# A change to a kernel

A Trainium2 kernel in raw Bass. Each change is traced through the code before it is run; then its result is given, and at the end why.

## The inputs

From the reference program:

~~~python
D_MODEL = 1024
BATCH = 1
SEQ = 512
DEPTH = 1
CTX_LEN = 256
GRID_W = 64
D_F = D_MODEL // 2
N_FG = 4
FG = D_F // N_FG
D_M = D_MODEL // 2
N_H = 4
DH = D_M // N_H
CHUNK = 64
CONV_K = 3
N_GATE_KINDS = 4
FORGET_BIAS_LO = 3.0
FORGET_BIAS_HI = 6.0
N_BRANCH = 2
N_EXPERTS = 16
CAP_FACTOR = 2
D_FF_E = D_MODEL
EPS = 1e-6
OFF_F = 0
OFF_QK = OFF_F + D_F
OFF_V = OFF_QK + 2 * D_M
OFF_O = OFF_V + D_M
OFF_G = OFF_O + D_M
OFF_BR = OFF_G + N_GATE_KINDS * N_H
IN_COLS = OFF_BR + N_BRANCH * D_MODEL
MEM_LEN = 256
CONV_DIM = 512
CONV_WIDTH = 31
FOX_HEADS = 8
FOX_HEAD_DIM = 64
FOX_DIM = FOX_HEADS * FOX_HEAD_DIM
Q_BLOCK = 128
XA_HEADS = 4
XA_HEAD_DIM = 128
XA_DIM = XA_HEADS * XA_HEAD_DIM
N_GROUPS = 4
EXPERTS_PER_GROUP = 4
N_EXPERTS_2 = N_GROUPS * EXPERTS_PER_GROUP
TOP_K = 2
EXPERT_FF = 256
SPLITS = (2 * CONV_DIM, FOX_DIM, FOX_DIM, FOX_DIM, FOX_HEADS, D_MODEL, D_MODEL)
IN_COLS_2 = sum(SPLITS)
_drawn_inputs = setup_inputs
def setup_inputs(seed=0):
    out = dict(first_inputs(seed))
    for name, value in second_inputs(seed + 1).items():
        if name != "x":
            out[name + "_2"] = value
    return out
def setup_inputs(seed=0):
    import zlib
    import numpy as np
    out = dict(_drawn_inputs(seed))
    spreads = {}
    factors = {'ctx': 2.721,
     'c_ctx': 2.727,
     'g_norm1': 3.52,
     'g_norm2': 3.233,
     'conv_dw_b_2': 3.342,
     'conv_ln_b_2': 4.357,
     'router_group_b_2': 4.934,
     'router_expert_b_2': 3.768}
    for name, (base, spread) in spreads.items():
        noise = np.random.default_rng([zlib.crc32(name.encode()), seed]).standard_normal(out[name].shape)
        drawn = base * np.exp(spread * noise) if base else spread * noise
        out[name] = __import__('jax').numpy.asarray(drawn.astype(out[name].dtype))
    for name, factor in factors.items():
        out[name] = (out[name] * factor).astype(out[name].dtype)
    return out
~~~

## The kernel

This version passes the check below. Parts that the changes do not touch are left out, as marked.

~~~python
from contextlib import ExitStack
import numpy as np
import concourse.bass as bass
from concourse import mybir
from concourse.alu_op_type import AluOpType as ALU
ACT = mybir.ActivationFunctionType
F32 = mybir.dt.float32
F32R = mybir.dt.float32r
AX_X = mybir.AxisListType.X
P = 128
T = 512
TC = 256
D = 1024
KD = D // P
TT = T // P
# ... lines 16 to 22 left out
QK_SCALE = float(P) ** -0.5
# ... lines 24 to 31 left out
NG, EPG = 4, 4
# ... lines 33 to 35 left out
BLK = 32
GROUP_STEP = 4
EXPERT_STEP = 11
NQUAD = -(-((2 * T + E2 * (BLK - 1)) // BLK) // 4)
NSLOT = 4
LATE = (NQUAD - 2, NQUAD - 1)
# ... lines 42 to 64 left out
QUARTER_EV = {name: sum({"plain": 8, "gate": 11, "residual": 0, "linear": 8}[kind] for _, kind in UNITS[:i]) for i, (name, _) in enumerate(UNITS)}
QUARTER_ADD = {name: sum({"plain": 6, "gate": 3, "residual": 14, "linear": 3}[kind] for _, kind in UNITS[:i]) for i, (name, _) in enumerate(UNITS)}
# ... lines 67 to 71 left out
    return 14 * SEVEN_OF[name] + 2 * SEVEN.index(which) + half + 1
def norm_out(name, k):
    return (KD + 1) * NORMS[name] + k + 2
PRODUCT_STAGES = [
    ("cT_mm", 4), ("xT_mm", 8), ("vec_mm", 1), ("k_mm", 8), ("v_mm", 2), ("gate_mm", 1), ("rows_mm", 1),
    ("q_mm", 4), ("tokg_mm", 1), ("kc_mm", 2), ("o_mm", 4), ("C0_mm", 4), ("Z_mm", 4), ("fu_mm", 4), ("mT_mm", 4),
# ... lines 78 to 84 stand in the diff
    ("n2_in", 8), ("n2_root", 1), ("km_ev", 4), ("vm_ev", 2), ("htok_ev", 8), ("hu_ready", 8), ("glu_ev", 4), ("v2_ev", 4),
    ("q2_ev", 4), ("k2_ev", 3), ("ln_part", 1), ("k2c_ev", 1), ("ln_sq", 4), ("ln_part2", 1), ("ln_std", 1), ("c_ready", 4), ("gc_s", 2), ("xa_in", 8),
# ... lines 87 to 93 stand in the diff
CONST = {"ident": 0, "ones": 128, "s_le_j": 256, "s_ge_j": 384, "future": 512, "dft": 640, "iota": 896, "pick": 960, "fold": 962, "desc": 982, "column": 986, "first": 990, "thresh": 994, "both_norms": 1010, "final_norm": 1011, "eps2": 1012, "column_row": 1013, "token_id": 1017}
NCONST = 1021
def constant_tables():
    i, j = np.arange(P)[:, None], np.arange(P)[None, :]
    table = np.zeros((P, NCONST))
    table[:, 0:128] = i == j
# ... lines 100 to 111 left out
    table[:, 986:990] = NQUAD * other
    table[:, 990:994] = EPG * other
    table[:, 994:1010] = BLK * np.arange(T // BLK)[None, :]
# ... lines 115 to 118 left out
    table[:, 1013:1017] = BLK * NQUAD * other
# ... lines 120 to 122 left out
    norm = float(T * P) ** -0.5
    dft = np.concatenate([np.cos(angle), -np.sin(angle)], axis=0) * norm
    dft[T // 2] = np.where(np.arange(T) % 2 == 0, norm, -norm)
    return table.astype(np.float32), dft.astype(np.float32)
def build(nc, A, out):
    with ExitStack() as ctx:
        def sb(name, *shape):
            return ctx.enter_context(nc.sbuf_tensor(name, list(shape), F32))
        sems = {}
        def sem(name):
            name = next((shared for shared, stages in SHARED.items() if name in stages), name)
            if name not in sems:
                sems[name] = ctx.enter_context(nc.semaphore(name))
            return sems[name]
        def reached(name, value):
            return sem(name), value + next((stages[name] for stages in SHARED.values() if name in stages), 0)
# ... lines 139 to 151 left out
        R7 = area("R7", 4104)
        SM = area("SM", 3072)
# ... lines 154 to 161 left out
        Mrow = sb("Mrow", 36, T)
        tokg = sb("tokg", P, 368)
        rowsB = sb("rowsB", 16, T)
        small = sb("small", P, 64)
        I32 = mybir.dt.int32
        block_expert = ctx.enter_context(nc.sbuf_tensor("block_expert", [1, 4 * NQUAD], I32))
# ... lines 168 to 173 stand in the diff
            return a.bitcast(F32)
        ident = const[:, 0:128]
        ones = const[:, 128:256]
        masks2 = const[:, 256:512].rearrange("p (d j) -> p d j", d=2)
        fold = const[:, CONST["fold"]:CONST["fold"] + 20]
        thin_gates = SM[:, 2048:2048 + T + TC]
# ... lines 180 to 184 left out
        PS = [ctx.enter_context(nc.psum_tensor(f"bank{i}", [P, 512], F32)) for i in range(8)]
# ... lines 186 to 193 left out
        rstd = R7[:, 0:768]
# ... lines 195 to 204 left out
        kcT = R7[:, 0:1024].rearrange("p (k t) -> p k t", k=KH)
        Vc = R7[:, 1024:2056].rearrange("p (t h d) -> p t h d", t=2, h=NH)
        kw = R7[:, 2056:4104].rearrange("p (t e h d) -> p t e h d", t=2, e=2, h=NH)
# ... lines 208 to 227 left out
        merged = R7[:, 0:4096].rearrange("p (k t) -> p k t", k=KD)
# ... lines 229 to 265 left out
        selc = R7[:, 0:512].rearrange("p (t e s) -> p t e s", t=TT, e=2)
        gc = R7[:, 512:1024].rearrange("p (t e s) -> p t e s", t=TT, e=2)
        hid = R7[:, 1024:2048].rearrange("p (e n) -> p e n", e=2)
        GT = R7[:, 2048:2560]
        ypair = R7[:, 2560:3584]
# ... lines 271 to 273 left out
        hu = R7[:, 0:4096].rearrange("p (k t) -> p k t", k=KD)
        both_sq = R14[:, :].rearrange("p (a k t) -> p a k t", a=2, k=KD)
        r_both, std_both, std_final, r_final = (SM[:, 1024 + T * i:1024 + T * (i + 1)] for i in range(4))
        ln_sq = R7[:, 1536:3584].rearrange("p (k t) -> p k t", k=KH)
        ln_part = R7[:, 3584:4096]
# ... lines 279 to 289 left out
        zero8 = R7[0:FOX_H, 0:T]
        rt = {}
        c = 0
        for name, dims in (("log", (TT, 20)), ("gmax", (TT,)), ("gpre", (TT, 4)), ("gexp", (TT, 4)), ("key", (TT, 4)), ("top", (TT,)),
                           ("gsel", (TT, 4)), ("mix", (TT, 4, 4)), ("esel", (TT, 4)), ("emax", (TT,)), ("d", (TT, 4)), ("p", (TT, 4)),
                           ("m1", (TT, 4)), ("d2", (TT, 4)), ("m2", (TT, 4)), ("chosen", (TT, 4, 4)), ("zero", (E2,)), ("gsum", (TT,)), ("pg", (TT,)),
                           ("psum", (TT,)), ("comb", (TT, 4, 4)), ("pos", (TT, 4, 4)), ("hit", (TT, 4, 4))):
            n = int(np.prod(dims))
            a = R7[:, c:c + n]
            if name == "chosen":
                chosen_rows = R7[:, c:c + n + E2]
# ... lines 301 to 307 left out
        over = R7[:, 1024:1280].rearrange("p (e n) -> p e n", e=E2)
        begun = R7[0:1, 1280:1280 + 4 * NQUAD * E2].rearrange("p (b e) -> p b e", b=4 * NQUAD)
        nblk, ends, before, first_block = (R7[:, 2048 + E2 * i:2048 + E2 * (i + 1)] for i in range(4))
        shifts, shift = (R7[:, 2128 + NG * i:2128 + NG * (i + 1)] for i in range(2))
        room = R7[:, 2136:2137]
        expert_row = R7[0:1, 2144:2144 + 4 * NQUAD]
        expert_prev = R7[0:1, 2192:2192 + 4 * NQUAD]
        pos8 = R7[:, 2240:2248]
        pos2 = pos8.rearrange("p (a t) -> p a t", a=2)
# ... lines 317 to 342 left out
        PTx = R7[:, 0:4096].rearrange("p (h m q) -> p h m q", h=4, m=2)
# ... lines 344 to 347 left out
        column, first, thresh = (const[:, CONST[n]:CONST[n] + k] for n, k in (("column", NG), ("first", NSLOT), ("thresh", T // BLK)))
        column_row = const[:, CONST["column_row"]:CONST["column_row"] + NSLOT]
        token_id = const[:, CONST["token_id"]:CONST["token_id"] + TT]
        row_hits, row_other = (SM[:, 2048 + T * i:2048 + T * (i + 1)].rearrange("p (t s) -> p t s", t=TT) for i in range(2))
        pos_in = tokg[:, 240:240 + 2 * TT * NSLOT].rearrange("p (a t c) -> p a t c", a=2, c=NSLOT)
        first_rows = R7[:, 3072:3072 + T].rearrange("p (t s) -> p t s", t=TT)
        second_rows = R7[:, 3584:3584 + T].rearrange("p (t s) -> p t s", t=TT)
        desc = const[:, CONST["desc"]:CONST["desc"] + 4].unsqueeze(1).broadcast_to([P, TT, 4])
# ... lines 356 to 359 left out
        rows_in = [a[:, D * i:D * (i + 1)] for a, n in ((R5, 2), (h_flat[:, 4096:6144], 2), (x_flat, 4), (R6, 4)) for i in range(n)]
        sgb = R7[:, 0:FF]
        hb = R7[:, FF:2 * FF]
        hbT = R7[:, 2 * FF:3 * FF].rearrange("p (i s) -> p i s", i=2)
        ybuf = [R7[:, 1024 * (a + 1):1024 * (a + 2)] for a in range(2)]
# ... lines 365 to 368 left out
        row_zeros = C0[:, :, :, :].rearrange("p a b c -> p (a b c)")[:, 0:D]
        x_sq = SM[:, 1024:3072].rearrange("p (t n) -> p t n", t=TT)
        x_ss = tokg[:, 40:48]
        x_ss4, x_std4, x_rstd4 = (tokg[:, 48 + TT * i:48 + TT * (i + 1)] for i in range(3))
        y_in = [a.rearrange("p (t d) -> p t d", t=TT) for a in (x_flat, R6[:, :])]
        late_hits = [R7[:, 3072 + T * i:3072 + T * (i + 1)].rearrange("p (t s) -> p t s", t=TT) for i in range(2)]
        late_other = SM[:, 2048 + T:2048 + 2 * T].rearrange("p (t s) -> p t s", t=TT)
        late_rows = [SM[:, 2048 + T * i:2048 + T * (i + 1)] for i in range(2)]
# ... lines 377 to 417 left out
        SEVEN_BANKS = {name: ((4, 5, 6, 7), (0, 1, 2, 3))[name[-1] == "1"] for name, kind in UNITS if kind != "plain"}
# ... lines 419 to 478 left out
        NMS = len(moe_slots)
# ... lines 480 to 488 left out
        block = ctx.enter_context(nc.Block())
        @block.sync
        def _(sp):
# ... lines 492 to 519 left out
            for n, (name, src, free, value) in enumerate(W):
# ... lines 521 to 526 left out
            def expert_slot(pair, i):
# ... lines 528 to 532 left out
                src = A[name][0].rearrange(rows, e=2, p=P)[:, bass.ds(pair, 1), e, 4 * half:4 * half + 4, :]
                place, landed, _ = moe_slots[i % NMS]
                sp.dma_start(place.rearrange("p (q k n) -> p q k n", q=1, k=4), src).then_inc(landed, 16)
# ... lines 536 to 556 left out
            for n, (name, src, free, value) in enumerate(W2):
# ... lines 558 to 574 left out
            def block_of_step(q, i):
                n = NQUAD * i + q
                return (bass.ds(sp.value_load(block_expert[0:1, n:n + 1], min_val=0, max_val=E2 - 1), 1),
                        sp.value_load(expert_change[0:1, n:n + 1], min_val=0, max_val=1))
            for n in range(len(W2) - NSLOT, len(W2)):
                name, free, value = W2[n][0], W2[n][2], W2[n][3]
                sp.wait_ge(*reached(free, value))
# ... lines 582 to 591 left out
            sp.dma_start(g_out, A["norm_final_g_2"].rearrange("(a n) -> a n", a=1).broadcast_to([P, D])).then_inc(sem("g_out_in"), 16)
            sp.wait_ge(*reached("block_tables", 1))
# ... lines 594 to 602 left out
            for q in range(1, NQUAD + 1):
                ago = here
                if q < NQUAD:
# ... lines 606 to 640 left out
        def wide_sum(pe, name, part_bank, bank):
# ... lines 642 to 647 left out
            nc.tensor.matmul(bank[:, :], pick[:, 0:1].broadcast_to([P, P]), sum_parts, start=True, stop=True).then_inc(sem("rms_fold"), 1)
# ... lines 649 to 656 left out
        def _(act):
            act.dma_start(const[:, :], A["consts"]).then_inc(sem("const_in"), 16)
            act.dma_start(c_tok, A["ctx"].rearrange("b (t p) d -> p (b t) d", p=P)).then_inc(sem("ctx_in"), 16)
# ... lines 660 to 678 left out
            def thin_copy(stage, dst, bank):
                act.wait_ge(sem("thin_mm"), stage)
                act.activation(dst, bank, ACT.Copy).then_inc(sem("thin_ev"), 1)
# ... lines 682 to 711 left out
            for j in range(4):
                act.wait_ge(sem("conv_q"), 9 * (j + 1))
                act.activation(qT[:, j, :], acc[:, j % 2, :], ACT.Silu).then_inc(sem("q_silu"), 1)
            for j in range(4):
                act.wait_ge(*reached("o_mm", j + 1))
                act.activation(oT[:, j, :], PS[j][:, :], ACT.Sigmoid).then_inc(sem("o_ev"), 1)
# ... lines 718 to 724 stand in the diff
                act.activation(Z[:, t, :, :], PS[4 + t][:, :].rearrange("p (g n) -> p g n", g=NH), ACT.Copy).then_inc(sem("Z_ev"), 1)
            for g in range(4):
                act.wait_ge(*reached("fu_mm", g + 1))
                act.activation(fuT[:, g, :], PS[g][:, :], ACT.Copy).then_inc(sem("fu_ev"), 1)
            def quarter_copies(name):
                dst = quarters(plain_out[name])
# ... lines 731 to 1005 left out
            def x_squares(j):
                half, t = j // TT, j % TT
                act.wait_ge(*reached("xtok_v", j + 1))
                if half:
                    act.wait_ge(*reached("x_sq", t + 1))
                act.activation(x_sq[:, t, :], x_tok2[:, t, 512 * half:512 * half + 512], ACT.Square, accum_out=x_ss[:, j:j + 1]).then_inc(sem("x_sq"), 1)
# ... lines 1012 to 1017 left out
            act.wait_ge(*reached("x_ss", 1))
            act.activation(x_std4, x_ss4, ACT.Sqrt, bias=small[:, 40:41], scale=1.0 / D).then_inc(sem("x_root"), 1)
            act.activation(small[:, 42:43], small[:, 40:41], ACT.Exp)
            def h_row(t):
                act.activation(h2_stage[:, t, :].rearrange("p (k q) -> p k q", k=KD), x_tok2[:, t, :].rearrange("p (q k) -> p k q", k=KD), ACT.Copy, scale=x_rstd4[:, t:t + 1]).then_inc(sem("h_rows"), 1)
            def write_row(t):
                act.wait_ge(*reached("h_rows", t + 1))
                act.dma_start(h_rows[P * t:P * (t + 1), :], h2_stage[:, t, :]).then_inc(sem("h_written"), 16)
            act.wait_ge(*reached("x_inverse", 1))
            act.wait_ge(*reached("xtok_v", 2 * TT))
            h_row(0)
            act.wait_ge(sem("g_v"), GROUP_STEP)
# ... lines 1030 to 1032 left out
            act.wait_ge(sem("g_v"), EXPERT_STEP)
# ... lines 1034 to 1041 left out
                if q:
                    act.wait_ge(sem("q_hid"), q)
                act.activation(sgb, PS[2 + q % 2][:, 0:FF], ACT.Silu).then_inc(sem("b_silu"), 1)
            def hidden_turned(q):
                act.wait_ge(sem("q_turn_h"), q + 1)
                if q:
                    act.wait_ge(sem("down_halves"), 2 * q)
# ... lines 1049 to 1064 stand in the diff
                silu(q)
                if q:
                    y_out(q - 1)
            hidden_turned(NQUAD - 1)
            y_out(NQUAD - 1)
            act.activation(small[:, 43:44], small[:, 40:41], ACT.Sqrt)
            for t in range(TT):
                act.wait_ge(*reached("out_sum", 2 * TT + 2 * t + 2))
# ... lines 1073 to 1076 left out
        def _(dve):
# ... lines 1078 to 1249 left out
            nc.vector.reduce_max(mend, a_r[:, T:T + TC], AX_X).then_inc(sem("rows_v"), 1)
# ... lines 1251 to 1447 left out
            nc.vector.memset(R7[:, 0:3584], 0.0).then_inc(sem("r_zero"), 1)
# ... lines 1449 to 1453 left out
            nc.vector.tensor_tensor(logit, lg, n2_rstd.unsqueeze(2).broadcast_to([P, TT, NE]), ALU.mult).then_inc(sem("aff_v"), 1)
            dve.wait_ge(*reached("aff_v", 2))
            nc.vector.tensor_tensor(logit, logit, shift_logit.unsqueeze(1).broadcast_to([P, TT, NE]), ALU.add).then_inc(sem("aff_v"), 1)
            dve.wait_ge(*reached("aff_v", 3))
            nc.vector.reduce_max(lmax, logit, AX_X).then_inc(sem("aff_v"), 1)
            dve.wait_ge(*reached("aff_v", 4))
            nc.vector.tensor_tensor(logit, logit, lmax.unsqueeze(2).broadcast_to([P, TT, NE]), ALU.subtract).then_inc(sem("aff_v"), 1)
            dve.wait_ge(sem("aff_s"), 1)
            nc.vector.reduce_sum(lsum, logit, AX_X).then_inc(sem("aff_v"), 1)
# ... lines 1463 to 1465 left out
            nc.vector.tensor_tensor(aff[:, :, 0:NE], logit, linv.unsqueeze(2).broadcast_to([P, TT, NE]), ALU.mult).then_inc(sem("aff_v"), 1)
# ... lines 1467 to 1491 left out
            nc.vector.tensor_tensor(wsmall[:, :, 40:60], wsmall[:, :, 40:60], v("moe", 0, KD).unsqueeze(2).broadcast_to([P, KD, 20]), ALU.mult).then_inc(sem("router_w"), 1)
            def pick_slots(pair):
                nc.vector.tensor_tensor(selc, iota.unsqueeze(1).unsqueeze(1).broadcast_to([P, TT, 2, CAP]),
                                        slot_t[:, :, bass.ds(pair * 2, 2)].unsqueeze(3).broadcast_to([P, TT, 2, CAP]), ALU.is_equal).then_inc(sem("sel_v"), 1)
            def weigh_slots(pair):
                nc.vector.tensor_tensor(gc, selc, aff[:, :, bass.ds(pair * 2, 2)].unsqueeze(3).broadcast_to([P, TT, 2, CAP]), ALU.mult).then_inc(sem("gc_v"), 1)
# ... lines 1498 to 1598 left out
            def weigh_scores(hp, blocks):
                for i in blocks:
                    for e in range(2):
# ... lines 1602 to 1614 left out
                        nc.vector.tensor_reduce(nmax[:, n:n + 1], L, AX_X, ALU.max, negate=True).then_inc(sem("L_v"), 1)
# ... lines 1616 to 1690 left out
            def maxima(h):
                dve.wait_ge(sem("xS_mm"), h + 1)
                for i in range(2):
                    nc.vector.tensor_reduce(xmax[:, h, 2 * i:2 * i + 2], PS[S_BANKS[h][i]][:, :].rearrange("p (i m) -> p i m", i=2), AX_X, ALU.max,
# ... lines 1695 to 1721 left out
            def x_turned_whole(j):
                half, t = j // TT, j % TT
                dve.wait_ge(sem("xtok_mm"), j + 1)
                nc.vector.tensor_copy(x_tok2[:, t, 512 * half:512 * half + 512], PS[4 + t][:, :]).then_inc(sem("xtok_v"), 1)
# ... lines 1726 to 1732 left out
            dve.wait_ge(*reached("x_sq", 2 * TT))
            nc.vector.tensor_tensor(x_ss4, x_ss[:, 0:TT], x_ss[:, TT:2 * TT], ALU.add).then_inc(sem("x_ss"), 1)
            dve.wait_ge(*reached("x_root", 1))
            nc.vector.reciprocal(x_rstd4, x_std4).then_inc(sem("x_inverse"), 1)
            dve.wait_ge(*reached("x_inverse", 1))
            chain = [0]
            def step(ins):
                chain[0] += 1
                ins.then_inc(sem("g_v"), 1)
                dve.wait_ge(sem("g_v"), chain[0])
            def tt(o, a, b, op):
                step(nc.vector.tensor_tensor(o, a, b, op))
            def last4(a):
                return a.unsqueeze(2).broadcast_to([P, TT, 4])
            def first_of(dst, behind):
                step(nc.vector.scalar_tensor_tensor(out=rt["key"], in0=behind, scalar=0.0, in1=desc, op0=ALU.is_equal, op1=ALU.mult))
                step(nc.vector.reduce_max(rt["top"], rt["key"], AX_X))
                tt(dst, desc, last4(rt["top"]), ALU.is_equal)
            def over_groups(a):
                return a.unsqueeze(3).broadcast_to([P, TT, 4, 4])
            def in_groups(a):
                return a.unsqueeze(2).broadcast_to([P, TT, 4, 4])
            nc.vector.memset(zero16, 0.0).then_inc(sem("r_zero"), 1)
            dve.wait_ge(*reached("rl_mm", 1))
            tt(rt["log"], PS[1][:, 0:80].rearrange("p (t n) -> p t n", t=TT), x_rstd4.unsqueeze(2).broadcast_to([P, TT, 20]), ALU.mult)
            tt(rt["log"], rt["log"], PS[1][:, 80:100].unsqueeze(1).broadcast_to([P, TT, 20]), ALU.add)
            gl = rt["log"][:, :, 0:4]
            el = rt["log"][:, :, 4:20].rearrange("p t (g j) -> p t g j", g=NG)
            step(nc.vector.reduce_max(rt["gmax"], gl, AX_X))
            tt(rt["gpre"], gl, last4(rt["gmax"]), ALU.subtract)
            assert chain[0] == GROUP_STEP
            first_of(rt["gsel"], rt["gpre"])
            tt(rt["mix"], el, over_groups(rt["gsel"]), ALU.mult)
            step(nc.vector.reduce_sum(rt["esel"], rt["mix"].rearrange("p t g j -> p t j g"), AX_X))
            step(nc.vector.reduce_max(rt["emax"], rt["esel"], AX_X))
            tt(rt["d"], rt["esel"], last4(rt["emax"]), ALU.subtract)
            assert chain[0] == EXPERT_STEP
            first_of(rt["m1"], rt["d"])
            step(nc.vector.scalar_tensor_tensor(out=rt["d2"], in0=rt["m1"], scalar=-1e30, in1=rt["d"], op0=ALU.mult, op1=ALU.add))
            step(nc.vector.reduce_max(rt["emax"], rt["d2"], AX_X))
            tt(rt["d2"], rt["d2"], last4(rt["emax"]), ALU.subtract)
            first_of(rt["m2"], rt["d2"])
            tt(rt["m1"], rt["m1"], rt["m2"], ALU.add)
            tt(rt["chosen"], over_groups(rt["gsel"]), in_groups(rt["m1"]), ALU.mult)
            dve.sem_inc(sem("chosen"), 1)
            dve.wait_ge(*reached("rank_mm", 1))
            tt(over, thresh.unsqueeze(1).broadcast_to([P, E2, T // BLK]), PS[2][:, 64:64 + E2].unsqueeze(2).broadcast_to([P, E2, T // BLK]), ALU.is_lt)
            step(nc.vector.reduce_sum(nblk, over, AX_X))
            step(nc.vector.tensor_tensor_scan(ends, nblk, zero16, 0.0, ALU.add, ALU.add))
            tt(before, ends, nblk, ALU.subtract)
            tt(shifts, column, before[:, 0:E2:EPG], ALU.subtract)
            step(nc.vector.tensor_tensor_scan(shift, shifts, shifts, 0.0, ALU.max, ALU.max))
            step(nc.vector.tensor_scalar(room, ends[:, E2 - 1:E2], -1.0, float(4 * NQUAD), ALU.mult, ALU.add))
            step(nc.vector.tensor_scalar(shift, shift, room, None, ALU.min))
            tt(first_block.rearrange("p (g j) -> p g j", g=NG), before.rearrange("p (g j) -> p g j", g=NG), shift.unsqueeze(2).broadcast_to([P, NG, EPG]), ALU.add)
            pos = rt["pos"].rearrange("p t g j -> p t (g j)")
            step(nc.vector.scalar_tensor_tensor(out=pos, in0=first_block.unsqueeze(1).broadcast_to([P, TT, E2]), scalar=float(BLK),
# ... lines 1790 to 1799 stand in the diff
            for a, rows in enumerate((first_rows, second_rows)):
                nc.vector.tensor_tensor(rows.rearrange("p t (c r) -> p t c r", c=NSLOT), in_block, pos_in[:, a, :, :].unsqueeze(3).broadcast_to([P, TT, NSLOT, BLK]),
# ... lines 1802 to 1807 stand in the diff
            step(nc.vector.reduce_sum(expert_row, begun, AX_X))
            step(nc.vector.tensor_scalar(expert_row, expert_row, -1.0, None, ALU.add))
            step(nc.vector.tensor_copy(by_column[:, :, 1:NQUAD], expert_row.rearrange("a (c q) -> a c q", c=NSLOT)[:, :, 0:NQUAD - 1]))
            step(nc.vector.tensor_copy(block_expert[:, :], expert_row))
            nc.vector.tensor_tensor(expert_change[:, :], expert_row, expert_prev, ALU.not_equal).then_inc(sem("block_tables"), 1)
            def find_rows(q):
                step(nc.vector.tensor_scalar(late_pos, pos_in, -float(BLK * q), None, ALU.add))
                for a, rows in enumerate((row_hits, row_other)):
                    step(nc.vector.tensor_tensor(rows.rearrange("p t (c r) -> p t c r", c=NSLOT), in_block, late_pos[:, a, :, :].unsqueeze(3).broadcast_to([P, TT, NSLOT, BLK]),
                                                 ALU.is_equal))
                nc.vector.tensor_tensor(row_hits, row_hits, row_other, ALU.add).then_inc(sem("row_hits"), 1)
            def name_rows(q):
                dve.wait_ge(*reached("ids_mm", q))
                nc.vector.tensor_copy(row_ids[:, q:q + 1], PS[4][:, q:q + 1]).then_inc(sem("row_ids"), 1)
            dve.wait_ge(*reached("x_sq", 2 * TT))
            find_rows(1)
            name_rows(1)
            dve.wait_ge(sem("g_s"), 2)
            step(nc.vector.reduce_sum(rt["gsum"], rt["gexp"], AX_X))
            step(nc.vector.reciprocal(rt["pg"], rt["gsum"]))
            tt(rt["p"], rt["p"], rt["m1"], ALU.mult)
            step(nc.vector.reduce_sum(rt["psum"], rt["p"], AX_X))
            step(nc.vector.reciprocal(rt["psum"], rt["psum"]))
            tt(rt["psum"], rt["psum"], rt["pg"], ALU.mult)
            tt(rt["p"], rt["p"], last4(rt["psum"]), ALU.mult)
            tt(rt["comb"], over_groups(rt["gsel"]), in_groups(rt["p"]), ALU.mult)
            for a in range(2):
                hit = rt["hit"].rearrange("p t g j -> p t (g j)")
                tt(hit, pos, pos2[:, a, :].unsqueeze(2).broadcast_to([P, TT, E2]), ALU.is_equal)
                tt(rt["hit"], rt["hit"], rt["comb"], ALU.mult)
                step(nc.vector.reduce_sum(wt2[:, a, :], hit, AX_X))
            def x_turned(q):
                for i in range(2):
# ... lines 1841 to 1843 left out
                    nc.vector.tensor_tensor(xb[q % 2][:, 4 * i:4 * i + 4, :], PS[i][:, :].rearrange("p (k s) -> p k s", k=4),
                                            moe_gain[:, 4 * i:4 * i + 4].unsqueeze(2).broadcast_to([P, 4, P]), ALU.mult).then_inc(sem("q_xb"), 1)
# ... lines 1846 to 1851 left out
            def late_weights(i):
                step(nc.vector.tensor_scalar(late_pos, pos_in, -float(BLK * LATE[i]), None, ALU.add))
                for a, rows in enumerate((late_hits[i], late_other)):
                    step(nc.vector.tensor_tensor(rows.rearrange("p t (c r) -> p t c r", c=NSLOT), in_block, late_pos[:, a, :, :].unsqueeze(3).broadcast_to([P, TT, NSLOT, BLK]),
                                                 ALU.is_equal))
                    tt(rows, rows, wt2[:, a, :].unsqueeze(2).broadcast_to([P, TT, P]), ALU.mult)
# ... lines 1858 to 1872 stand in the diff
                    dve.wait_ge(*reached("late_mm", q - 8))
                    nc.vector.tensor_copy(late_rows[q - 9], PS[4][:, :]).then_inc(sem("late_rows"), 1)
            dve.wait_ge(sem("g_out_in"), 16)
            def add_experts(t):
                for a in range(2):
                    if a == 0:
                        dve.wait_ge(sem(f"y_in{t}"), 16 * 2)
                    else:
                        dve.wait_ge(*reached("out_sum", 2 * t + 1))
                    nc.vector.scalar_tensor_tensor(out=x_tok2[:, t, :], in0=y_in[a][:, t, :], scalar=wt2[:, a, t:t + 1], in1=x_tok2[:, t, :],
                                                   op0=ALU.mult, op1=ALU.add).then_inc(sem("out_sum"), 1)
# ... lines 1884 to 1889 left out
            def add_late(t):
                dve.wait_ge(*reached("out_sum", 2 * t + 2))
                for half in range(2):
                    dst = x_tok2[:, t, 512 * half:512 * (half + 1)]
                    dve.wait_ge(*reached("join_mm", 2 * t + half + 1))
                    nc.vector.tensor_tensor(dst, dst, PS[2 * t + half][:, :], ALU.add).then_inc(sem("out_sum"), 1)
            for t in range(TT):
                add_experts(t)
            for t in range(TT):
                add_late(t)
                if t:
                    scale_out(t - 1)
            scale_out(TT - 1)
        @block.gpsimd
# ... lines 1904 to 1923 stand in the diff
                    nc.gpsimd.indirect_dma_start(y_in[a][:, t, :], None, y_rows, bass.IndirectOffsetOnAxis(ap=token_slot[:, TT * a + t:TT * a + t + 1], axis=0)).then_inc(sem(f"y_in{t}"), 16)
        @block.tensor
        def _(pe):
            freed = {}
            def take(bank, s, value):
                if bank in freed:
                    pe.wait_ge(*freed[bank])
                freed[bank] = reached(s, value)
                return PS[bank]
# ... lines 1933 to 2063 left out
            def thin_sum(dst, parts, tiles, n, copied, bias=None):
                pe.wait_ge(sem("thin_ev"), copied)
# ... lines 2066 to 2069 left out
            pe.wait_ge(sem("zeros_by_pool"), 1)
            pe.wait_ge(sem("wsmall_in"), 80)
            pe.wait_ge(sem("rowb_in"), 64)
            thin_product([(take(6, "thin_ev", 1), slice(0, T)), (take(7, "thin_ev", 2), slice(T, T + TC))], 0)
# ... lines 2074 to 2100 left out
            for r in range(8):
                row = 32 * (r // 4) + r % 4
                ins = nc.tensor.matmul(b[:, 360 + r:361 + r], ident[0:36, row:row + 1].broadcast_to([36, 128]), m0, start=True, stop=True)
# ... lines 2104 to 2162 left out
            def maxima_spread(h):
                for e in range(2):
                    b = take(e, "mb_ev", 2 * h + e + 1)
                    r = 32 * e + h
                    nc.tensor.matmul(b[:, :], ident[0:36, r:r + 1].broadcast_to([36, 128]), Mrow[:, :], start=True, stop=True).then_inc(sem("mb_mm"), 1)
# ... lines 2168 to 2209 left out
            product(b[:, 0:16], [(mods[:, 24 + k, 0:1].broadcast_to([P, P]), wsmall[:, k, 16:32]) for k in range(KD)]).then_inc(sem("shift_mm"), 1)
# ... lines 2211 to 2213 left out
            part, b = take(PART_BANK, "rms_part", WIDE["n2"]), take(6, "thin_ev", 3)
# ... lines 2215 to 2236 left out
            nc.tensor.matmul(take(4, "rms_std", NORMS["n2"] + 1)[:, :], pick[:, 0:1].broadcast_to([P, P]), n2_parts, start=True, stop=True).then_inc(sem("rms_fold"), 1)
# ... lines 2238 to 2269 left out
            for name, value in (("km_ev", 4), ("vm_ev", 2), ("slot_ready", 1), ("rms_std", NORMS["n2"] + 1), ("htok_ev", 8)):
                pe.wait_ge(*reached(name, value))
# ... lines 2272 to 2282 left out
            def expert_weights(pair, i):
# ... lines 2284 to 2286 left out
                place, landed, before = moe_slots[i % NMS]
                pe.wait_ge(landed, pair * (16 * 12 // NMS) + (before + 16 * (i // NMS + 1)))
                return [place[:, 1024 * k:1024 * (k + 1)] for k in range(4)]
# ... lines 2290 to 2376 left out
            for k in range(KD):
# ... lines 2378 to 2384 left out
                if k == 6:
                    pe.wait_ge(sem("rms_part"), WIDE["n3"])
                    nc.tensor.matmul(take(4, "rms_std", NORMS["nf"] + 1)[:, :], both_norms.broadcast_to([P, P]), sum_parts, start=True, stop=True).then_inc(sem("rms_fold"), 1)
                    nc.tensor.matmul(take(6, "rms_std", NORMS["n3"] + 1)[:, :], final_norm.broadcast_to([P, P]), sum_parts, start=True, stop=True).then_inc(sem("rms_fold"), 1)
# ... lines 2389 to 2400 left out
            thin_product([(take(6, "thin_ev", 4), slice(0, T))], 32)
# ... lines 2402 to 2424 left out
            def fold_sums(copied, bank, s_read, value):
                pe.wait_ge(*reached(copied, 1))
                return nc.tensor.matmul(take(bank, s_read, value)[:, :], pick[:, 0:1].broadcast_to([P, P]), ln_part, start=True, stop=True)
            def decays(hp):
                for e in range(2):
                    b = take(6 + e, "cb_ev", 2 * hp + e + 1)
                    h = 2 * hp + e
                    nc.tensor.matmul(b[:, :], ident[0:FOX_H, h:h + 1].broadcast_to([FOX_H, 128]), c_row[0:FOX_H, :], start=True, stop=True).then_inc(sem("cb_mm"), 1)
# ... lines 2433 to 2559 left out
            nc.tensor.matmul(take(4, "rms_std", NORMS["n4"] + 1)[:, :], pick[:, 0:1].broadcast_to([P, P]), sum_parts, start=True, stop=True).then_inc(sem("rms_fold"), 1)
# ... lines 2561 to 2576 left out
            def turn_whole(half):
                for t in range(TT):
                    b = take(4 + t, "xtok_v", TT * half + t + 1)
# ... lines 2580 to 2588 left out
                    pe.wait_ge(sem("x4"), 4)
                    turn_whole(0)
            pe.wait_ge(*reached("router_w", 1))
            thin_product([(take(0, "thin_ev", 5), slice(0, T))], 40, (sem("x4"), lambda k: k + 1), of=xT)
            turn_whole(1)
            b = take(1, "g_v", 2)
            nc.tensor.matmul(b[:, 80:100], ones[0:1, :], rowb[0:1, 24:44], start=True, stop=True)
# ... lines 2596 to 2602 stand in the diff
            for t in range(TT):
                n = TT - t
                ins = nc.tensor.matmul(b[:, E2 * (t + 1):E2 * (TT + 1)].rearrange("p (n e) -> p n e", n=n), ones, chosen[:, t:t + 1, :].broadcast_to([P, n, E2]),
                                       start=False, stop=(t == TT - 1))
            ins.then_inc(sem("rank_mm"), 1)
            def name_rows(q):
                pe.wait_ge(sem("row_hits"), q)
                if q > 1:
                    pe.wait_ge(sem("row_ids"), q - 1)
                product(PS[4][:, q:q + 1], [(row_hits[:, t, :], token_id[:, t:t + 1]) for t in range(TT)]).then_inc(sem("ids_mm"), 1)
            def pick_rows():
                pe.wait_ge(*reached("h_rows", TT))
                pe.wait_ge(*reached("first_hits", 3))
# ... lines 2616 to 2622 left out
            def turn_rows(q):
                pe.wait_ge(sem(f"rows_in{q % 4}"), 16 * (q // 4 + (1 if q % 4 else 0)))
                for i in range(2):
                    if q:
                        pe.wait_ge(sem("q_xb"), 2 * (q - 1) + i + 1)
                    for k in range(4):
                        c = 128 * (4 * i + k)
                        ins = nc.tensor.transpose(PS[i][:, 128 * k:128 * (k + 1)], rows_in[q][:, c:c + 128], ident)
# ... lines 2631 to 2638 left out
            def gate_up(q, half):
                pe.wait_ge(sem(f"half{half}_in"), 16 * (4 * (q + 2) - 1))
                n = slice(FF * half, FF * half + FF)
                for k in range(KD):
                    for i in range(4):
                        r = slice(BLK * i, BLK * (i + 1))
                        ins = nc.tensor.matmul(PS[2 + q % 2][r, n], xb[q % 2][:, k, r], ring_jk[i][:, half, k, :],
                                               start=(k == 0), stop=(k == KD - 1), tile_position=(0, BLK * i))
                ins.then_inc(sem("gate_up_halves"), 1)
            def down(q):
# ... lines 2649 to 2652 left out
                for half in range(2):
                    for f in range(2):
                        c = 1024 * f + 512 * half
                        for i in range(4):
                            r = slice(BLK * i, BLK * (i + 1))
                            ins = nc.tensor.matmul(PS[6 + half][r, :], hbT[:, f, r], down_s[:, i, c:c + 512], start=(f == 0), stop=(f == 1), tile_position=(0, BLK * i))
                    ins.then_inc(sem("down_halves"), 1)
            def turn_late(i):
                pe.wait_ge(*reached("late_hits", 2))
                if i:
                    pe.wait_ge(*reached("late_rows", i))
                for t in range(TT):
                    ins = nc.tensor.transpose(PS[4][:, 128 * t:128 * (t + 1)], late_hits[i][:, t, :], ident)
                ins.then_inc(sem("late_mm"), 1)
            def join(i, t):
                for half in range(2):
                    ins = nc.tensor.matmul(PS[2 * t + half][:, :], late_rows[i][:, 128 * t:128 * (t + 1)], ybuf[LATE[i] % 2][:, 512 * half:512 * (half + 1)],
# ... lines 2670 to 2676 stand in the diff
                pe.wait_ge(sem("q_xb"), 2 * (q + 1))
                if q >= 2:
                    pe.wait_ge(sem("q_hid"), q - 1)
                gate_up(q, 0)
# ... lines 2681 to 2692 stand in the diff
            turn_hidden(NQUAD - 1)
            pe.wait_ge(*reached("late_rows", 2))
            pe.wait_ge(sem("q_xb"), 2 * NQUAD)
            pe.wait_ge(sem("q_y"), 2 * (LATE[0] + 1))
            join(0, 0)
            down(NQUAD - 1)
            join(0, 1)
            pe.wait_ge(sem("q_y"), 2 * NQUAD)
# ... lines 2701 to 2705 left out
def kernel(**inputs):
# ... lines 2707 to 2712 left out
    for name, a in sent.items():
        arrays[f"in_{name}"] = a
        A[name] = nc.dram_tensor(f"in_{name}", a.shape, mybir.dt.from_np(a.dtype), kind="ExternalInput").ap()
    out = nc.dram_tensor("out", (1, T, D), F32, kind="ExternalOutput").ap()
# ... lines 2717 to 2719 left out
~~~

## The check

Each version is built for the chip and then run in the instruction-level simulator with its race detector on. The run must end, and the outputs must be finite and agree with the reference within bounds. A version can fail by a data race, a semaphore race, a deadlock, NaN or inf, wrong values, a read of memory that it has not written, or a refusal by the build. The simulator fills memory that was never written with NaN and refuses most reads of bytes that still belong to an earlier tile.

## Change 1, to the kernel above

~~~diff
--- before.py
+++ after.py
@@ -78,7 +78,7 @@
     ("shift_mm", 1), ("logit_mm", 1), ("km_mm", 1), ("affT_mm", 1), ("km2_mm", 3), ("vm_mm", 1),
     ("slotT_mm", 1), ("vm2_mm", 1), ("htok_mm", 8), ("glu_mm", 2), ("a_mm", 2), ("glu2_mm", 1), ("a2_mm", 1), ("glu3_mm", 1), ("a3_mm", 1), ("v2_mm", 4), ("q2_mm", 1), ("f_mm", 1), ("q2b_mm", 3), ("fT_mm", 1), ("k2_mm", 3),
     ("lnp_mm", 1), ("k2c_mm", 1), ("lnm_mm", 1), ("lnp2_mm", 1), ("lnq_mm", 1), ("ab_mm", 8), ("xo_mm", 8), ("rl_mm", 1),
-    ("rank_mm", 1), ("ids_mm", NQUAD - 1), ("late_mm", 2), ("join_mm", 8),
+    ("rank_mm", 1), ("ids_mm", 1), ("late_mm", 2), ("join_mm", 8),
 ]
 COPY_STAGES = [
     ("xT_ev", 8), ("k_silu", 8), ("v_ev", 2), ("gate_s", 3), ("rows_s", 3), ("q_silu", 4), ("o_ev", 4), ("C0_ev", 4), ("Z_ev", 4), ("fu_ev", 4),
@@ -87,7 +87,7 @@
     ("x_sq", 8), ("x_root", 1), ("h_rows", 4),
 ]
 VECTOR_STAGES = [("gains1", 2), ("u_fold", 12), ("kw_ev", 16), ("gains2", 1), ("shift_logit", 1), ("aff_v", 8), ("gain_both", 1), ("router_w", 1), ("glu_s", 2), ("a_s", 2), ("f_v", 5), ("c_v", 1),
-                 ("xtok_v", 8), ("x_ss", 1), ("x_inverse", 1), ("chosen", 1), ("token_slots", 2), ("first_hits", 3), ("block_tables", 1), ("late_hits", 2), ("late_rows", 2), ("out_sum", 16)]
+                 ("xtok_v", 8), ("x_ss", 1), ("x_inverse", 1), ("chosen", 1), ("first_hits", 3), ("token_slots", 1), ("block_tables", 1), ("late_hits", 2), ("late_rows", 2), ("out_sum", 16)]
 def bases(stages):
     return {name: sum(n for _, n in stages[:i]) for i, (name, _) in enumerate(stages)}
 SHARED = {"product_done": bases(PRODUCT_STAGES), "copy_done": bases(COPY_STAGES), "vector_done": bases(VECTOR_STAGES)}
@@ -168,6 +168,9 @@
         expert_change = ctx.enter_context(nc.sbuf_tensor("expert_change", [1, 4 * NQUAD], I32))
         token_slot = ctx.enter_context(nc.sbuf_tensor("token_slot", [P, 2 * TT], I32))
         row_ids = ctx.enter_context(nc.sbuf_tensor("row_ids", [P, NQUAD], I32))
+        token_ids = ctx.enter_context(nc.sbuf_tensor("token_ids", [P, TT], I32))
+        row_table = ctx.enter_context(nc.sbuf_tensor("row_table", [P, NQUAD], I32))
+        id_table = nc.dram_tensor("id_table", (P * NQUAD, 1), I32, kind="Internal").ap()
         h_rows = nc.dram_tensor("h_rows", (T, D), F32, kind="Internal").ap()
         y_rows = nc.dram_tensor("y_rows", (P * NQUAD, D), F32, kind="Internal").ap()
         def full(a):
@@ -718,7 +721,7 @@
             for h in range(NH):
                 act.wait_ge(*reached("C0_mm", h + 1))
                 if h == 0:
-                    act.wait_ge(sem("rows_blank"), 16 * NSLOT)
+                    act.wait_ge(sem("rows_blank"), 16 * (len(LATE) + 1))
                 act.activation(C0[:, :, h, :], PS[2 + h % 2][:, 0:258].rearrange("p (e d) -> p e d", e=2), ACT.Copy).then_inc(sem("C0_ev"), 1)
             for t in range(4):
                 act.wait_ge(*reached("Z_mm", t + 1))
@@ -1049,16 +1052,14 @@
                 act.activation(hbT, PS[5][:, 0:FF].rearrange("p (i s) -> p i s", i=2), ACT.Copy).then_inc(sem("q_hidT"), 1)
             def y_out(q):
                 if q >= 2:
-                    act.wait_ge(sem(f"y_out{q % 2}"), 16 * NSLOT * (q // 2))
+                    act.wait_ge(sem(f"y_out{q % 2}"), 16 * (q // 2))
                 for half in range(2):
                     act.wait_ge(sem("down_halves"), 2 * q + half + 1)
                     act.activation(ybuf[q % 2][:, 512 * half:512 * (half + 1)], PS[6 + half][:, :], ACT.Copy).then_inc(sem("q_y"), 1)
                 if q in LATE:
                     return
                 act.wait_ge(sem("q_y"), 2 * (q + 1))
-                by_step = y_rows.rearrange("(c q r) d -> q c r d", c=NSLOT, q=NQUAD)
-                for c in range(NSLOT):
-                    act.dma_start(by_step[q, c], ybuf[q % 2][BLK * c:BLK * (c + 1), :]).then_inc(sem(f"y_out{q % 2}"), 16)
+                act.dma_start(y_rows.rearrange("(p q) d -> q p d", q=NQUAD)[q], ybuf[q % 2]).then_inc(sem(f"y_out{q % 2}"), 16)
             for q in range(NQUAD):
                 if q:
                     hidden_turned(q - 1)
@@ -1790,10 +1791,8 @@
                                                 in1=PS[2][:, 0:64].rearrange("p (t e) -> p t e", t=TT), op0=ALU.mult, op1=ALU.add))
             tt(rt["pos"], rt["pos"], rt["chosen"], ALU.mult)
             step(nc.vector.reduce_max(pos2[:, 0, :], pos, AX_X))
-            nc.vector.tensor_scalar(token_slot[:, 0:TT], pos2[:, 0, :], -1.0, 0.0, ALU.add, ALU.max).then_inc(sem("token_slots"), 1)
             step(nc.vector.reduce_sum(pos2[:, 1, :], pos, AX_X))
             tt(pos2[:, 1, :], pos2[:, 1, :], pos2[:, 0, :], ALU.subtract)
-            nc.vector.tensor_scalar(token_slot[:, TT:2 * TT], pos2[:, 1, :], -1.0, 0.0, ALU.add, ALU.max).then_inc(sem("token_slots"), 1)
             step(nc.vector.tensor_tensor(pos_in, pos2.unsqueeze(3).broadcast_to([P, 2, TT, NSLOT]),
                                          column_row.unsqueeze(1).unsqueeze(1).broadcast_to([P, 2, TT, NSLOT]), ALU.subtract))
             in_block = iota[:, 0:BLK].unsqueeze(1).unsqueeze(1).broadcast_to([P, TT, NSLOT, BLK])
@@ -1802,6 +1801,17 @@
                                         ALU.is_equal).then_inc(sem("first_hits"), 1)
             dve.wait_ge(*reached("first_hits", 2))
             nc.vector.tensor_tensor(first_rows, first_rows, second_rows, ALU.add).then_inc(sem("first_hits"), 1)
+            place, in_column, rows_before, column_hits, row_hits8 = (R7[:, c:c + n] for c, n in ((2304, 8), (2312, 8), (2320, 8), (2328, 24), (2352, 88)))
+            step(nc.vector.tensor_copy(token_ids[:, :], token_id))
+            step(nc.vector.tensor_scalar(place, pos8, 1.0, None, ALU.max))
+            tt(column_hits.rearrange("p (n c) -> p n c", n=2 * TT), place.unsqueeze(2).broadcast_to([P, 2 * TT, NSLOT - 1]), column_row[:, 1:NSLOT].unsqueeze(1).broadcast_to([P, 2 * TT, NSLOT - 1]), ALU.is_gt)
+            step(nc.vector.reduce_sum(in_column, column_hits.rearrange("p (n c) -> p n c", n=2 * TT), AX_X))
+            step(nc.vector.scalar_tensor_tensor(out=rows_before, in0=in_column, scalar=-float(BLK * NQUAD), in1=place, op0=ALU.mult, op1=ALU.add))
+            tt(row_hits8.rearrange("p (n q) -> p n q", n=2 * TT), rows_before.unsqueeze(2).broadcast_to([P, 2 * TT, NQUAD - 1]), thresh[:, 1:NQUAD].unsqueeze(1).broadcast_to([P, 2 * TT, NQUAD - 1]), ALU.is_gt)
+            step(nc.vector.reduce_sum(rows_before, row_hits8.rearrange("p (n q) -> p n q", n=2 * TT), AX_X))
+            step(nc.vector.tensor_scalar(rows_before, rows_before, -float(BLK * NQUAD - 1), -float(NQUAD), ALU.mult, ALU.add))
+            step(nc.vector.scalar_tensor_tensor(out=place, in0=in_column, scalar=-float(BLK * (NQUAD - 1)), in1=place, op0=ALU.mult, op1=ALU.add))
+            nc.vector.scalar_tensor_tensor(out=token_slot[:, :], in0=place, scalar=float(NQUAD), in1=rows_before, op0=ALU.mult, op1=ALU.add).then_inc(sem("token_slots"), 1)
             by_column = expert_prev.rearrange("a (c q) -> a c q", c=NSLOT)
             step(nc.vector.tensor_copy(by_column[:, :, 0], first[0:1, :]))
             tt(begun, iota[0:1, 0:4 * NQUAD].unsqueeze(2).broadcast_to([1, 4 * NQUAD, E2]), first_block[0:1, :].unsqueeze(1).broadcast_to([1, 4 * NQUAD, E2]), ALU.is_gt)
@@ -1858,15 +1868,10 @@
                 nc.vector.tensor_tensor(late_hits[i], late_hits[i], late_other, ALU.add).then_inc(sem("late_hits"), 1)
             dve.wait_ge(sem("moe_gain_in"), 16)
             x_turned(0)
-            find_rows(2)
             for q in range(NQUAD):
-                if q + 2 < NQUAD:
-                    name_rows(q + 2)
                 if q + 1 < NQUAD:
                     x_turned(q + 1)
                 hidden(q)
-                if q + 3 < NQUAD:
-                    find_rows(q + 3)
                 if q in (5, 6):
                     late_weights(q - 5)
                 if q in (9, 10):
@@ -1904,20 +1909,32 @@
         def _(pool):
             nc.gpsimd.memset(wsmall[:, :, 60:72], 0.0).then_inc(sem("zeros_by_pool"), 1)
             nc.gpsimd.memset(row_zeros, 0.0).then_inc(sem("zeros_by_pool"), 1)
-            pool.wait_ge(sem("zeros_by_pool"), 2)
+            nc.gpsimd.memset(row_table[:, :], 0).then_inc(sem("zeros_by_pool"), 1)
+            pool.wait_ge(sem("zeros_by_pool"), 3)
             pool.wait_ge(sem("h_ready"), 2 * KD)
-            late_part = y_rows.rearrange("(c q r) d -> c (q r) d", c=NSLOT, q=NQUAD)
-            for c in range(NSLOT):
-                nc.gpsimd.dma_start(late_part[c, BLK * LATE[0]:BLK * NQUAD, :], row_zeros[0:2 * BLK, :]).then_inc(sem("rows_blank"), 16)
-            pool.wait_ge(sem("rows_blank"), 16 * NSLOT)
+            for q in LATE:
+                nc.gpsimd.dma_start(y_rows.rearrange("(p q) d -> q p d", q=NQUAD)[q], row_zeros).then_inc(sem("rows_blank"), 16)
+            nc.gpsimd.dma_start(id_table.rearrange("(p q) a -> p (q a)", q=NQUAD), row_table[:, :]).then_inc(sem("rows_blank"), 16)
+            pool.wait_ge(sem("rows_blank"), 16 * (len(LATE) + 1))
+            pool.wait_ge(*reached("token_slots", 1))
+            for i in range(2 * TT):
+                nc.gpsimd.indirect_dma_start(id_table, bass.IndirectOffsetOnAxis(ap=token_slot[:, i:i + 1], axis=0), token_ids[:, i % TT:i % TT + 1], None).then_inc(sem("ids_out"), 16)
             pool.wait_ge(sem("h_written"), 16 * TT)
             for q in range(1, NQUAD):
-                pool.wait_ge(sem("row_ids"), q)
+                if q == 1:
+                    pool.wait_ge(sem("row_ids"), 1)
+                if q == 2:
+                    pool.wait_ge(sem("ids_out"), 16 * 2 * TT)
+                    nc.gpsimd.dma_start(row_table[:, :], id_table.rearrange("(p q) a -> p (q a)", q=NQUAD)).then_inc(sem("ids_back"), 16)
+                    pool.wait_ge(sem("ids_back"), 16)
                 if q == 8:
                     pool.wait_ge(sem("q_turn_x"), 2)
-                nc.gpsimd.indirect_dma_start(rows_in[q], None, h_rows, bass.IndirectOffsetOnAxis(ap=row_ids[:, q:q + 1], axis=0)).then_inc(sem(f"rows_in{q % 4}"), 16)
+                if q >= 5:
+                    pool.wait_ge(sem(f"rows_in{q % 4}"), 16 * ((q - 4) // 4 + (1 if q % 4 else 0)))
+                ids = row_ids if q == 1 else row_table
+                nc.gpsimd.indirect_dma_start(rows_in[q], None, h_rows, bass.IndirectOffsetOnAxis(ap=ids[:, q:q + 1], axis=0)).then_inc(sem(f"rows_in{q % 4}"), 16)
             for a in range(2):
-                pool.wait_ge(sem(f"y_out{a}"), 16 * NSLOT * (LATE[0] // 2))
+                pool.wait_ge(sem(f"y_out{a}"), 16 * (LATE[0] // 2))
             pool.wait_ge(sem("q_turn_x"), 2 * NQUAD)
             for t in range(TT):
                 for a in range(2):
@@ -2596,7 +2613,7 @@
             thin_sum(b, thin, TT, 20, 5).then_inc(sem("rl_mm"), 1)
             pe.wait_ge(*reached("chosen", 1))
             pe.wait_ge(sem("x4"), KD)
-            b = take(2, "token_slots", 2)
+            b = take(2, "token_slots", 1)
             chosen = rt["chosen"].rearrange("p t g j -> p t (g j)")
             pe.wait_ge(sem("r_zero"), 4)
             nc.tensor.matmul(b[:, 0:E2 * (TT + 1)], const[:, CONST["s_le_j"]:CONST["s_le_j"] + P], chosen_rows, start=True, stop=False)
@@ -2670,7 +2687,7 @@
                                            start=(i == 0), stop=(i == 1))
                     if i == 1:
                         ins.then_inc(sem("join_mm"), 1)
-            for name, value in (("xtok_v", 2 * TT), ("x_sq", 2 * TT), ("thin_ev", 5), ("g_v", 2), ("token_slots", 2)):
+            for name, value in (("xtok_v", 2 * TT), ("x_sq", 2 * TT), ("thin_ev", 5), ("g_v", 2), ("token_slots", 1)):
                 pe.wait_ge(*reached(name, value))
             pick_rows()
             for q in range(NQUAD):
@@ -2681,12 +2698,10 @@
                 if q:
                     turn_hidden(q - 1)
                 gate_up(q, 1)
-                if q + 2 < NQUAD:
-                    name_rows(q + 2)
                 if q + 1 < NQUAD:
                     turn_rows(q + 1)
                 if q in (9, 10):
-                    pe.wait_ge(sem("row_ids"), NQUAD - 1)
+                    pe.wait_ge(sem("row_ids"), 1)
                     turn_late(q - 9)
                 if q:
                     down(q - 1)
~~~

### Trace

1. Hunks in order.
 - `ids_mm` goes from NQUAD-1 to 1; in VECTOR_STAGES `token_slots` moves behind `first_hits` and drops from 2 to 1.
 - New SBUF tensors `token_ids` and `row_table`, new DRAM `id_table`.
 - ACT: the `rows_blank` wait becomes 16*(len(LATE)+1); `y_out` makes one DMA per step into a strided `y_rows`.
 - DVE: two `token_slot` writes removed; a ten-instruction chain in R7 columns 2304 to 2439 added; the looped `find_rows`/`name_rows` removed.
 - Pool: third memset, new blanking, 8 scatters, a read-back, gathers from `row_table`, new `rows_in` waits.
 - PE: `token_slots` waits become 1, looped `name_rows` removed, `row_ids` wait becomes 1.

2. Constants. E2 is 16 by NG*EPG: (1024+496)//32 = 47, rounded up over 4, so NQUAD = 12, LATE = (10, 11), and `y_rows` and `id_table` have 1536 rows.

3. Shared counters. Does the DVE increment order match the new table? It issues `first_hits` twice, waits for 2, issues the third, then the chain, then `token_slots`, then `block_tables`. The table reads first_hits 3, token_slots 1, block_tables 1. One increment and one count are both gone, so later bases agree. For `ids_mm`, the removed PE calls named q = 2..11, ten of the eleven counted; the remaining call for q = 1 lies in left-out lines, and the old total 11 requires it. DVE keeps `find_rows(1)` and `name_rows(1)`. Closed.

4. Does the chain compute the new row number? Take pos = 384c+32q+r+1. `place` is max(pos,1). `column_hits` compares with `column_row[:, 1:NSLOT]`, 384, 768, 1152 given the BLK*NQUAD*other table, so the count is c. `rows_before` = pos-384c = 32q+r+1. Against `thresh[:, 1:NQUAD]` = 32..352 the count is q. Next, `rows_before` = -383q-12. `place` = pos-352c = 32c+32q+r+1. Then 12*place + rows_before = 12(32c+r)+384q-383q = 12(32c+r)+q. First slot: pos 1 gives 0. Middle: pos 417 (c=1,q=1,r=0) gives 12*32+1 = 385. Last: pos 1536 gives 12*127+11 = 1535. In bounds and exact in fp32.

5. Shapes and hazards. 8*3 = 24 and 8*11 = 88 match the areas, ending at 2440. Named neighbours are `pos8` at 2240:2248, `expert_prev` ending at 2240 and `first_rows` at 3072; `begun` ends at 2048. Every chain instruction before the last is a `step` or `tt`, which waits on `g_v`; the last reads completed values. In-place outputs coincide element by element with their input. All operands start at partition 0, so the quadrant hang does not arise.
 - Could ACT overwrite 2304.. through `ybuf[1]` (2048:3072) too soon? PE waits `("token_slots", 1)` before `pick_rows`, and ACT writes `ybuf` after `down_halves`. Ordered.
 - Do left-out names share those columns? `wt2` and `late_pos` are needed after `ybuf[1]` is written, so they cannot live there. Other left-out names cannot be tested.

6. PE bank 2: `take(2, "token_slots", 1)`. Its readers, `over` and `pos`, precede the `token_slots` instruction. Bank 4: `turn_late` now waits row_ids 1, which follows the sole remaining copy of `PS[4][:, 1:2]`. Closed.

7. `y_rows` layout. `(p q) d -> q p d` at q gives row 12p+q, with p = 32c+r, matching step 4. Blanks at q = 10 and 11 cover exactly the late slots. `row_zeros` is [128,1024], which pool memsets whole. ACT waits 48 on `rows_blank` before overwriting C0, which equals three DMAs. `y_out0` counts q = 0,2,4,6,8, total 80; `y_out1` counts 1,3,5,7,9, total 80; pool waits 16*5 = 80. For q=2 the buffer wait is 16, for q=11 it is 80. Closed. Steps' writes interleave in DRAM but share no row.

8. `id_table`. Pool memsets `row_table`, waits `zeros_by_pool` 3, sends zeros and waits 48. Then it waits `token_slots` before the scatters. `token_ids` is written by a `step` earlier on DVE, so its bytes are complete. Index i = a*TT+t matches `pos8` "(a t)", and i % TT picks the token id. Are rows repeated within or between scatters? Each token and expert pair holds its own position, so no. The Trainium skill's DMA page says indices in one scatter must be unique; that holds. No order exists between the 8 scatters, and none is needed for distinct rows, unless a checker widens a scatter to the whole table; the lines do not settle that.

9. Read-back. Pool waits `ids_out` 128 = 8*16, reads into `row_table`, then waits `ids_back` 16. All scatters must finish for 128, so sharing the semaphore is sound. The first read of `row_table`, as DMA source, finished under `rows_blank`, so the overwrite is ordered. `row_table[p,q]` = id_table[12p+q], the token of slot (p,q); empty slots hold 0, a valid row of `h_rows`.

10. `rows_in` semaphores, without pacing by `row_ids`. q=5 waits rows_in1 at 16 (gather 1 done); q=8 waits rows_in0 at 16*(4//4+0) = 16 (gather 4); q=11 waits rows_in3 at 32 (gathers 3 and 7). q=4 is first on rows_in0. PE waits q=4:16, q=5:32, q=8:32, q=11:48. Each semaphore has one DMA in flight; closed.

11. Do gathers now overwrite live data? There are 11 distinct destinations. Gathers 4 to 7 hit `x_flat`, read as `xT` by `turn_whole` and `thin_product`. Pool waited row_ids 1, which follows `ids_mm`; that product needs `row_hits` from DVE after `rank_mm`, and PE issues these reads before `rank_mm`. The Trainium skill's TensorE page has matmuls complete in program order. Gathers 8 to 11 hit R6, with `q_turn_x` 2 awaited first. For `h_flat`, the position of `h2_stage` is left out; its DMA reads are covered by `h_written`, but a `pick_rows` read is not covered unless it lies in R6, which the q == 8 guard suggests.

12. Removed DVE waits. `name_rows(q+2)` also ordered DVE behind `gate_up(q, 1)`. `x_turned(q+1)` overwrites the `xb` read by `gate_up(q-1)`; `hidden(q-1)` precedes it on DVE and must consume that bank's result, though its wait is left out. `late_rows` overwrites `row_hits` after DVE waited `ids_mm` 1. `late_hits` follows `x_turned`, hence `pick_rows`' reads.

13. Deadlock. Pool needs `token_slots` (DVE behind `rank_mm`), `h_written` (ACT) and row_ids 1; none needs a gather. `q_turn_x` 2 comes from the first turn, before PE waits for gather 1. Closed.

14. Forecast: counts and arithmetic agree. The riskiest new access is the set of unordered scatters into `id_table`; distinct rows and `pool.wait_ge(sem("ids_out"), 16 * 2 * TT)` close it. The remaining doubt is a data race from earlier gathers or a coarse view of scatters. A pass is expected.

Verdict before the run: it passes the check (chance of passing: 73 in 100).

### Result

The version passed the check. It also gave the right result on a Trainium2 chip.

## Why change 1 passed

A near version deadlocked:

~~~text
DeadlockException: Deadlock detected!
simulate(): machine quiescent with 15 timeline(s) still parked — deadlock:
  Core 0: PE waits for DVE, DVE waits for PE.
  The program has branches, so an instruction said to be still to come may never run.
  Core 0: PE is stuck at I-9658 (EventSemaphore, just before kernel.py:2665): q_xb (Sem242) is 2 and must be >= 4. DVE I-5481 (TensorTensor, kernel.py:1854) would add 1,
~~~

From that version to this one:

~~~diff
--- before.py
+++ after.py
@@ -1869,13 +1869,8 @@
             dve.wait_ge(sem("moe_gain_in"), 16)
             x_turned(0)
-            find_rows(2)
             for q in range(NQUAD):
-                if q + 2 < NQUAD:
-                    name_rows(q + 2)
                 if q + 1 < NQUAD:
                     x_turned(q + 1)
                 hidden(q)
-                if q + 3 < NQUAD:
-                    find_rows(q + 3)
                 if q in (5, 6):
                     late_weights(q - 5)
@@ -1935,4 +1930,6 @@
                 if q == 8:
                     pool.wait_ge(sem("q_turn_x"), 2)
+                if q >= 5:
+                    pool.wait_ge(sem(f"rows_in{q % 4}"), 16 * ((q - 4) // 4 + (1 if q % 4 else 0)))
                 ids = row_ids if q == 1 else row_table
                 nc.gpsimd.indirect_dma_start(rows_in[q], None, h_rows, bass.IndirectOffsetOnAxis(ap=ids[:, q:q + 1], axis=0)).then_inc(sem(f"rows_in{q % 4}"), 16)
~~~

It could break most easily where PE and DVE must drop the same work. PE keeps one `ids_mm` product, for q = 1, as `("ids_mm", 1)` says. The DVE loop therefore may no longer call `name_rows(q + 2)`, whose first line is `dve.wait_ge(*reached("ids_mm", q))`. In the passing version it does not.

The near version had removed `name_rows(q + 2)` from PE but kept it on DVE, ahead of `x_turned(q + 1)`. At q = 0 DVE calls `name_rows(2)`. Its wait is the shared `product_done` count one past the `ids_mm` stage, which only PE's later `late_mm` increment could supply. PE stood in the trip q = 1 at `pe.wait_ge(sem("q_xb"), 2 * (q + 1))`, needing 4. `x_turned(0)` had given 2; the other two come from `x_turned(1)`, behind the parked DVE wait. The message shows this: `q_xb (Sem242) is 2 and must be >= 4`, with a DVE TensorTensor still to add 1, and `PE waits for DVE, DVE waits for PE`. It does not print the DVE wait, so naming it rests on the code.

The rule, from the code and the message: a wait on a count whose increment was removed parks its engine, and every increment behind it, unless a later increment on the same counter can arrive without them.

The trace in hindsight. The forecast was right. Step 3 decided it: it paired the PE products with the DVE copies, one each, so no DVE wait looks for an `ids_mm` that PE no longer issues. Step 13 looked for a cycle from Pool alone and left out the PE and DVE pair over `q_xb`; step 3's count is what closes it. The recounts hold: NQUAD 12, columns ending at 2440, slots 0, 385 and 1535, `rows_in` waits 16, 16 and 32.

Steps 5, 11, 12 and 13 rested partly on left-out lines: other names in R7, the place of `h2_stage`, the wait in `hidden`, the increments of `q_turn_x`. The pass settles for the simulator the doubts over scatters and early gathers; the right result on the chip agrees but does not prove every order.

To carry over. When a per-step product is removed from one engine's loop, list each wait on its count in the other engines' loops and check that it is gone too, especially one standing before an increment that the first engine needs.
